# A change to a kernel

A Trainium2 kernel in Tile. Each change is traced through the code before it is run; then its result is given, and at the end why.

## The inputs

From the reference program:

~~~python
D_MODEL = 1024
BATCH = 1
SEQ = 256
DEPTH = 2
F32 = jnp.float32
GRID_W = 64
CTX_LEN = 256
N_BRANCH = 4
MIX_W = 512
HEAD_DIM = 64
RMS_EPS = 1e-6
HY_BANDS = 16
HY_EMB = 1 + 2 * HY_BANDS
HY_FFN = 64
HY_DECAY_TARGET = 1e-2
HY_SHORT_PCT = 0.3
HY_LONG_PCT = 1.5
RW_HEADS = MIX_W // HEAD_DIM
RW_DECAY_RANK = 64
RW_A_RANK = 64
RW_G_RANK = 128
RW_DECAY_SCALE = 0.606531
RW_GN_EPS = 64e-5
RW_SPLITS = (MIX_W, MIX_W, MIX_W, RW_DECAY_RANK, RW_DECAY_RANK, RW_A_RANK, RW_A_RANK, RW_G_RANK)
RW_IN = sum(RW_SPLITS)
S5_GROUP = 16
S5_GROUPS = MIX_W // S5_GROUP
S5_STATE = 64
S5_DT_MIN = 1e-3
S5_DT_MAX = 1e-1
GLA_HEADS = 4
GLA_DK = MIX_W // 2
GLA_DV = MIX_W
GLA_HK = GLA_DK // GLA_HEADS
GLA_HV = GLA_DV // GLA_HEADS
GLA_GATE_RANK = 16
GLA_GATE_NORM = 16.0
GLA_CHUNK = 64
GLA_SPLITS = (GLA_DK, GLA_DK, GLA_DV, GLA_DV, GLA_GATE_RANK, GLA_GATE_RANK)
GLA_IN = sum(GLA_SPLITS)
D_FF = 2816
N_EXPERTS = 8
TOP_K = 2
D_FF_EXPERT = 3584
MOE_BLOCK = 128
N_MOE = DEPTH // 2
~~~

The reference program's inputs, by name, type and shape:

~~~text
x: float32 [1, 256, 1024]
c: float32 [1, 1024]
ctx: float32 [1, 256, 1024]
c_ctx: float32 [1024]
ada_w: float32 [2, 1024, 6144]
ada_b: float32 [2, 6144]
norm_mix_g: float32 [2, 1024]
norm_ffn_g: float32 [2, 1024]
w_in: float32 [2, 1024, 9632]
hy_conv_w: float32 [2, 3, 1536]
hy_conv_b: float32 [2, 1536]
hy_f_w1: float32 [2, 33, 64]
hy_f_b1: float32 [2, 64]
hy_f_w2: float32 [2, 64, 64]
hy_f_b2: float32 [2, 64]
hy_f_w3: float32 [2, 64, 1024]
hy_f_b3: float32 [2, 1024]
hy_bias: float32 [2, 512]
rw_mu: float32 [2, 2, 1920]
rw_w0: float32 [2, 2, 512]
rw_w_up: float32 [2, 2, 64, 512]
rw_a0: float32 [2, 2, 512]
rw_a_up: float32 [2, 2, 64, 512]
rw_g_up: float32 [2, 128, 512]
rw_k_k: float32 [2, 512]
rw_k_a: float32 [2, 512]
rw_r_k: float32 [2, 8, 64]
rw_ln_g: float32 [2, 512]
rw_ln_b: float32 [2, 512]
s5_a_re: float32 [2, 2, 32, 64]
s5_a_im: float32 [2, 2, 32, 64]
s5_log_dt: float32 [2, 2, 32]
s5_b_re: float32 [2, 32, 64, 16]
s5_b_im: float32 [2, 32, 64, 16]
s5_c_re: float32 [2, 32, 16, 64]
s5_c_im: float32 [2, 32, 16, 64]
s5_d: float32 [2, 512]
s5_glu_w: float32 [2, 512, 512]
s5_glu_b: float32 [2, 512]
gla_gate_up: float32 [2, 2, 16, 256]
gla_gate_b: float32 [2, 2, 256]
gla_norm_g: float32 [2, 128]
w_branch: float32 [2, 4, 512, 1024]
w_out: float32 [2, 1024, 1024]
ffn_w1: float32 [1, 1024, 2816]
ffn_w3: float32 [1, 1024, 2816]
ffn_w2: float32 [1, 2816, 1024]
moe_router_w: float32 [1, 1024, 8]
moe_router_b: float32 [1, 8]
moe_w1: float32 [1, 8, 1024, 3584]
moe_w3: float32 [1, 8, 1024, 3584]
moe_w2: float32 [1, 8, 3584, 1024]
final_norm_g: float32 [1024]
~~~

## The kernel

This version passes the check below. Parts that the changes do not touch are left out, as marked.

~~~python
import math
from contextlib import ExitStack
import numpy as np
import concourse.bass as bass
import concourse.tile as tile
from concourse import mybir
F32 = mybir.dt.float32
FR = mybir.dt.float32r
I32 = mybir.dt.int32
U32 = mybir.dt.uint32
AF = mybir.ActivationFunctionType
OP = mybir.AluOpType
AX = mybir.AxisListType
PSUM = bass.MemoryType.PSUM
D = 1024
NL = 2
T = 256
TT = 2 * T
# ... lines 19 to 48 left out
def _win_table():
# ... lines 50 to 52 left out
    names += [f"gate{m}_{d}" for m in range(4) for d in range(8)]
# ... lines 54 to 64 left out
def host_arrays(inp):
# ... lines 66 to 70 left out
    cc = np.stack([a["c_ctx"], a["c"][0]], axis=1)
    out["cv"] = np.ascontiguousarray(cc.reshape(8, 128, 2).transpose(1, 0, 2))
# ... lines 73 to 78 left out
    for l in range(NL):
# ... lines 80 to 87 left out
        for j in range(4):
# ... lines 89 to 99 left out
            for d in range(8):
                put(f"gate{j}_{d}", C_GATE + j * D + d * 128)
# ... lines 102 to 150 left out
    for l in range(NL):
        for d in range(2):
            r = slice(64 * d, 64 * d + 64)
# ... lines 154 to 184 left out
def host_consts():
# ... lines 186 to 189 left out
    al = (s < t).astype(f)
# ... lines 191 to 193 left out
    mf = np.concatenate([al, rf], axis=1)
    mb = np.concatenate([al, rb], axis=1)
# ... lines 196 to 204 left out
    same = (s2 // 64) == (t2 // 64)
    sl, tl = s2 % 64, t2 % 64
    crf = ((sl <= tl).astype(f) - (sl <= 31).astype(f)) * same / 16
    cuf = (sl <= tl) * same / 16
    crb = ((sl >= tl).astype(f) - (sl >= 32).astype(f)) * same / 16
    cub = (sl >= tl) * same / 16
    lcf = (sl > tl) * same / 16
    lcb = (sl < tl) * same / 16
    c["glac"] = np.concatenate([crf, cuf, crb, cub, lcf, lcb, (sl <= tl) * same, (sl >= tl) * same],
                               axis=1).astype(f)
    n = np.arange(256)
    th = np.pi * (2 * n + 1) / 512.0
    ang = n[:, None] * th[None, :]
    C, S = np.cos(ang), np.sin(ang)
    ft = [M.reshape(2, 128, 256).transpose(1, 0, 2) for M in (C, S, C.T / 256.0, S.T / 256.0)]
    c["dft"] = np.ascontiguousarray(np.stack(ft, axis=1)).astype(f)
    t = (np.arange(256, dtype=f) / f(255))
    fr = np.linspace(1e-4, 15, 16, dtype=f)
    a = (f(2.0 * math.pi / 256) * np.arange(256, dtype=f))[:, None] * fr[None, :]
    c["hyz"] = np.ascontiguousarray(np.concatenate([t[:, None], np.cos(a), -np.sin(a)], axis=1).T).astype(f)
    rates = np.abs(np.linspace(math.log(1e-2) / 1.5, math.log(1e-2) / 0.3, 512, dtype=f))
    de = np.exp(-t[:, None] * rates[None, :]).astype(f)
    c["hydec"] = np.ascontiguousarray(de.reshape(2, 128, 512).transpose(1, 0, 2))
    s5c = np.zeros((128, 96), f)
    j = np.arange(8)
    s5c[:64, 0:8], s5c[64:, 0:8] = j, 7 - j
    s5c[:64, 8:16], s5c[64:, 8:16] = 8 - j, j + 1
    s5c[:, 16:80] = np.arange(64)
    q = np.arange(128) % 32
    s5c[:, 80:96] = (q[:, None] == np.arange(16)[None, :])
    c["s5c"] = s5c
    tr = (np.arange(128)[:, None] < np.arange(128)[None, :]).astype(f)
    c["moec"] = np.concatenate([tr, np.ones((128, 128), f), np.tile(np.arange(128, dtype=f), (128, 1)),
                                np.tile(np.arange(8, dtype=f), (128, 1))], axis=1)
    c["rwc"] = np.concatenate([mf, mb, bd, rst, np.concatenate([J, J], axis=0)], axis=1)
    return c
RWC = {"mf": (0, 128), "mb": (128, 128), "bd": (256, 128), "rst": (384, TT), "J": (384 + TT, 64)}
FQ = (((1, 0, 2, 1, 2, 0),) * 4, ((1, 0, 2, 1, 1, 0),) * 4)
WB = ((4, 3), (4, 4))
# ... lines 244 to 250 stand in the diff
        self.ctx, self.tc, self.nc, self.A, self.out = ctx, tc, tc.nc, A, out
        self.dumps, self.stop, self.log = dump, stop, None
        nc = tc.nc
        self.P = ctx.enter_context(tc.tile_pool(name="persist", bufs=1))
        self.PS = ctx.enter_context(tc.tile_pool(name="psum", bufs=1, space=PSUM))
        self.banks(mm=(0, 1, 2), mx=(3, 4, 5, 6, 7))
        self.s5bufs, self.hybufs = 1, 1
        P = self.P
        jpool = tc.tile_pool(name="jp", bufs=1)
        jp = jpool.__enter__().tile([128, 128], F32, name="jp")
        nc.gpsimd.iota(jp, pattern=[[1, 128]], base=0, channel_multiplier=-1, allow_small_or_imprecise_dtypes=True)
        self.identr = P.tile([128, 128], FR, name="ident")
        self.ident = self.identr.bitcast(F32)
        nc.vector.tensor_scalar(self.identr, jp, 0.0, None, op0=OP.is_equal)
        jpool.__exit__(None, None, None)
        self.ones = P.tile([128, 1], F32, name="ones")
        nc.vector.memset(self.ones, 1.0)
        self.eps = P.tile([128, 2], F32, name="eps")
        nc.vector.memset(self.eps[:, 0:1], 1e-6)
        nc.vector.memset(self.eps[:, 1:2], 64e-5)
    def phase(self, name):
        if self.log is not None:
            self.log.append((self.nc.get_next_instruction_name(), name))
    def rc(self, name):
        o, n = RWC[name]
        return self.rwc[:, o:o + n]
    def mark(self, name, ap):
        if self.dumps is not None and name in self.dumps:
            t = self.nc.dram_tensor("dbg_" + name, list(ap.shape), F32, kind="ExternalOutput").ap()
# ... lines 280 to 290 left out
        return self.ps("mm")
    def mx_ps(self):
        return self.ps("mx")
    def mm(self, out, lhsT, rhs, start=True, stop=True):
        return self.nc.tensor.matmul(out, lhsT, rhs, start=start, stop=stop, skip_group_check=True)
    def wsplit(self, src, cols=1024, pool=None, hi="a", lo="p", bufs=None):
        pool = pool or self.W
        out = []
        for o in range(0, cols, 512):
            n = min(512, cols - o)
            w = pool.tile([128, 512], F32, name="w", bufs=bufs or self.wb[0])
            self.nc.sync.dma_start(w[:, 0:n], src[:, o:o + n])
            wh = pool.tile([128, 512], FR, name="wh", bufs=self.wb[1])
            wl = pool.tile([128, 512], FR, name="wl", bufs=self.wb[1])
            self.split(w[:, 0:n], wh[:, 0:n], wl[:, 0:n], hi, lo)
# ... lines 306 to 309 left out
    def split(self, x, xh, xl, hi="a", lo="p"):
# ... lines 311 to 315 left out
        (nc.gpsimd if lo == "p" else nc.vector).tensor_tensor(xl, x, xh.bitcast(F32), op=OP.subtract)
        return xh, xl
    def mm3(self, out, wh, wl, xh, xl, start=True, stop=True):
        self.mm(out, wh, xh, start=start, stop=False)
        self.mm(out, wh, xl, start=False, stop=False)
        self.mm(out, wl, xh, start=False, stop=stop)
# ... lines 322 to 326 left out
    def ada(self, l, r, pool, ring="mx", nb=5):
# ... lines 328 to 346 left out
        row = pool.tile([128, 512], F32, name="adar", bufs=1)
# ... lines 348 to 351 left out
        for q in range(4):
            nc.tensor.transpose(mps[:, 128 * q:128 * q + 128], row[:, 128 * q:128 * q + 128], self.ident)
# ... lines 354 to 369 left out
    def norm(self, h, g, sc, sh, out, s0=0, lo=None, pool=None):
        nc = self.nc
        with ExitStack() as es:
            pl = es.enter_context(self.tc.tile_pool(name="normp", bufs=1))
            ts = slice(s0 * T, TT)
            ss = self.mx_ps()
# ... lines 376 to 379 left out
            rv = rs[:, 2 * s0:4]
            nc.scalar.activation(rv, ss[:, 2 * s0:4], AF.Sqrt, bias=self.eps[:, 0:1], scale=1.0 / D)
            nc.vector.reciprocal(rv, rv)
            bc = self.mx_ps()
            for t in range(2 * s0, 4):
                self.mm(bc[:, t * 128:t * 128 + 128], rs[:, t:t + 1].to_broadcast([128, 128]), self.ident)
# ... lines 386 to 393 left out
            nc.vector.scalar_tensor_tensor(am, sc, 1.0, g[:, :, None].to_broadcast([128, 8, 2]), op0=OP.add,
                                           op1=OP.mult)
            for k in range(8):
                for s in range(s0, 2):
                    sl = slice(s * T, s * T + T)
                    b = sh[:, k, s:s + 1]
                    if lo is None:
                        x = out[:, k]
                        nc.vector.scalar_tensor_tensor(x, h[s][:, k], am[:, k, s:s + 1], bc[:, sl], op0=OP.mult,
# ... lines 403 to 406 left out
                    nc.vector.scalar_tensor_tensor(x, h[s][:, k], am[:, k, s:s + 1], bc[:, sl], op0=OP.mult,
                                                   op1=OP.mult)
                    nc.scalar.activation(out[:, k, sl], x, AF.Identity, bias=b)
                    nc.vector.scalar_tensor_tensor(lo[:, k, sl], x, b, out[:, k, sl].bitcast(F32), op0=OP.add,
                                                   op1=OP.subtract)
    def proj(self, l, name, ts, lo="p"):
        p = self.mm_ps()
        w = self.wsplit(self.A["win"][l, WIN[name]], lo=lo)
# ... lines 415 to 427 left out
    def rwkv(self, l, dst, yo):
        nc, A, tc = self.nc, self.A, self.tc
        last = l == NL - 1
        full = slice(0, TT)
        ots = slice(T, TT) if last else full
        c0 = 2 if last else 0
        cc = range(c0, 4)
        q0, nq = 2 * c0, 8 - 2 * c0
        no = TT - ots.start
        V_, G_ = nc.vector, nc.gpsimd
        self.banks(mm=(0, 1), mx=(2, 3), bx=(4, 5, 6), po=(7,))
        with ExitStack() as es:
# ... lines 440 to 460 left out
            nc.scalar.activation(sgd, sgd, AF.Tanh, scale=0.5)
            V_.tensor_scalar(sgd, sgd, 0.5, 0.5, op0=OP.mult, op1=OP.add)
            Wt = R.tile([128, 16, 128], F32, name="Wz")
            G_.memset(Wt, 0.0)
            bd = self.rc("bd")
            def pre(i):
                self.phase(f"rw{l}.{i}.pre")
                up = R.tile([128, 3, 128], F32, name="rwup", bufs=2)
                nc.sync.dma_start(up, A["rw_up"][l].rearrange("p (z i c) -> p z i c", z=3, i=4)[:, :, i])
                kt = R.tile([128, TT], F32, name="kt")
                self.shift(self.proj(l, f"rwk{i}", full), full, 4 + i, kt)
                self.fill(self.early)
                vt = R.tile([128, TT], F32, name="vt")
                self.shift(self.proj(l, f"rwv{i}", full), full, 8 + i, vt)
                self.fill(self.early)
                rt = R.tile([128, no], F32, name="rt")
                self.shift(self.proj(l, f"rwr{i}", ots), ots, i, rt)
                self.fill(self.early)
                t_ = R.tile([128, TT], F32, name="t0")
                nc.scalar.activation(t_, kt, AF.Square, scale=self.v("rw_kk", i))
                p = self.mx_ps()
                self.mm(p, bd, t_)
                nkk = R.tile([128, TT], F32, name="nkk")
                nc.scalar.activation(t_, p, AF.Sqrt)
                V_.tensor_scalar(t_, t_, 1e-12, -1.0, op0=OP.max, op1=OP.mult)
                V_.reciprocal(t_, t_)
                V_.scalar_tensor_tensor(nkk, kt, self.v("rw_kk", i), t_, op0=OP.mult, op1=OP.mult)
                return up, kt, vt, rt, nkk
            nxt = pre(0)
# ... lines 490 to 496 stand in the diff
                    p = self.mm_ps()
                    self.mm(p, up[64 * d:64 * d + 64, 0], twd[64 * d:64 * d + 64, :])
                    lw = R.tile([128, TT], F32, name="t0")
                    nc.scalar.activation(lw, p, AF.Tanh, bias=hv[:, 4 * d + i:4 * d + i + 1], scale=0.5)
                    V_.tensor_scalar(lw, lw, -0.5 * RW_C, -0.5 * RW_C, op0=OP.mult, op1=OP.add)
                    cum = R.tile([128, TT], F32, name="t1")
                    way = slice(None, None, 1 - 2 * d)
                    V_.tensor_tensor_scan(cum[:, way], self.rc("rst"), lw[:, way], 0.0, OP.mult, OP.add)
                    PP = R.tile([128, 8, 65], F32, name="PP")
                    cv = cum.rearrange("p (c t) -> p c t", c=8)
                    if d == 0:
                        G_.memset(PP[:, :, 0:1], 1.0)
                        Pc, Pv, Pt = PP[:, :, 1:65], PP[:, :, 0:64], cv[:, :, 63]
                    else:
                        G_.memset(PP[:, :, 64:65], 1.0)
                        Pc, Pv, Pt = PP[:, :, 0:64], PP[:, :, 1:65], cv[:, :, 0]
                    nc.scalar.activation(Pc, cv, AF.Exp)
                    pt_ = R.tile([128, 8], F32, name="Pt", bufs=3)
                    nc.scalar.activation(pt_, Pt, AF.Exp)
                    Pi = R.tile([128, TT], F32, name="Pi")
                    nc.scalar.activation(Pi, cum, AF.Exp, scale=-1.0)
                    p = self.mm_ps()
                    self.mm(p, up[64 * d:64 * d + 64, 1], sad[64 * d:64 * d + 64, :])
                    ta = R.tile([128, TT], F32, name="t2")
                    nc.scalar.activation(ta, p, AF.Tanh, bias=hv[:, 8 + 4 * d + i:8 + 4 * d + i + 1], scale=0.5)
                    kd = R.tile([128, TT], F32, name="t3")
                    V_.tensor_scalar(kd, ta, hv[:, 16 + i:17 + i], hv[:, 20 + i:21 + i], op0=OP.mult, op1=OP.add)
                    V_.tensor_mul(kd, kd, kt)
                    if d == 0:
                        G_.tensor_copy(ks, kd[:, ots])
                    else:
                        G_.tensor_add(ks, ks, kd[:, ots])
                    V_.scalar_tensor_tensor(ta, ta, 1.0, nkk, op0=OP.add, op1=OP.mult)
                    BK = R.tile([128, 4, 4, 64], F32, name="BK")
                    def ch(x):
                        v_ = x.rearrange("p (a b t) -> p a b t", a=4, b=2)
                        return v_ if d == 0 else v_[:, :, :, ::-1]
                    rv = (lambda x: x) if d == 0 else (lambda x: x[:, :, ::-1])
# ... lines 535 to 544 stand in the diff
                        for c in range(4):
                            cix = 4 * q + c
                            nc.tensor.transpose(pt[:, c * 128:c * 128 + 128],
                                                BK[:, cix // 2, 2 * (cix % 2):2 * (cix % 2) + 2, :], self.ident)
                        nc.scalar.activation(bkt[:, 4 * q:4 * q + 4, :], pt, AF.Copy)
# ... lines 550 to 556 stand in the diff
                    if d == 0:
                        for c2 in range(4):
                            nc.tensor.transpose(pt[:, c2 * 128:c2 * 128 + 128], vt[:, c2 * 128:c2 * 128 + 128],
                                                self.ident)
                        ev, od = 0, 64
                    else:
                        for o in range(2):
                            sl = slice(64 * o, 64 * o + 64)
                            self.mm(pt[sl], self.rc("J")[sl], FV[0][sl, 1 - o:8:2])
                        ev, od = 64, 0
# ... lines 567 to 598 stand in the diff
                        for h in range(2):
# ... lines 600 to 606 stand in the diff
                self.phase(f"rw{l}.{i}.inv")
                bv = R.tile([128, no], F32, name="bv")
                V_.scalar_tensor_tensor(ks, rt, self.v("rw_rk", i), ks, op0=OP.mult, op1=OP.mult)
                p = self.mx_ps()
                self.mm(p[:, ots], bd, ks)
                V_.tensor_mul(bv, p[:, ots], vt[:, ots])
                Ai = R.tile([128, 32, 32], F32, name="Ai")
                Xi = R.tile([128, 32, 32], F32, name="Xi")
# ... lines 615 to 625 stand in the diff
                for s in range(31):
                    n, m = 31 - s, s + 1
                    pv = Pr[:, 0:n * m].rearrange("p (a b) -> p a b", a=n)
                    V_.tensor_mul(pv, Ai[:, s + 1:32, s:s + 1].to_broadcast([128, n, m]),
                                  Xi[:, s:s + 1, 0:m].to_broadcast([128, n, m]))
                    V_.tensor_add(Xi[:, s + 1:32, 0:m], Xi[:, s + 1:32, 0:m], pv)
                xt = Pr.rearrange("p (t s) -> p t s", t=32)
                V_.transpose(Pr, xf)
                for q in range(4):
                    sl = slice(32 * q, 32 * q + 32)
                    nc.scalar.activation(Wt[sl, :, sl].rearrange("p s t -> p t s"), xt[sl, :, 0:16], AF.Copy)
                while self.early:
                    self.fill(1)
                if i == 0:
                    y = dst()
                self.fill(FQ[l][i][2])
                if i < 3:
                    nxt = pre(i + 1)
                self.phase(f"rw{l}.{i}.fil")
                self.fill(FQ[l][i][5])
                po = self.ps("po")
                EV, GG, ZZ = [], [], []
                self.phase(f"rw{l}.{i}.b0")
                for d in range(2):
                    Ev = R.tile([128, 4, 2, 64], F32, name="Ev", tag="O" if d else "Ev")
                    EV.append(Ev)
                    B_, fv = BB[d], FV[d]
                    for q in range(2):
                        py = self.ps("bx")
                        pv = py.rearrange("p (s c) -> p s c", s=4)
                        for s in range(4):
                            self.mm(pv[:, s, :], Wt[:, 8 * d + 4 * q + s, :], B_[:, 4 * q + s, :], start=(s == 0),
# ... lines 658 to 663 left out
                        for s in range(4):
                            for o in (0, 64):
                                self.mm(p2v[o + 32:o + 64, s, :], U2[o:o + 32, d, 4 * q + s, :], y1[o:o + 32, s, :])
                        V_.tensor_copy(y2[32:64], p2v[32:64])
                        nc.scalar.activation(y2[96:128], p2v[96:128], AF.Copy)
                        for s in range(4):
                            for o in (32, 96):
                                sl = slice(o, o + 32)
                                self.mm(pv[sl, s, :], Wt[sl, 8 * d + 4 * q + s, sl], y2[sl, s, :], start=False,
# ... lines 673 to 676 left out
                        nc.scalar.activation(fv[0:64, 4 * q:4 * q + 4:2], fvv[0:64], AF.Copy)
                        V_.tensor_copy(fv[64:128, 4 * q + 1:4 * q + 4:2], fvv[64:128])
                for d in range(2):
                    GT = R.tile([128, 8, 128], F32, name="GT", tag=("S1" if d else "S0") if last else "Ai" if d else "Pr")
                    GG.append(GT)
                    Ev, bkt = EV[d], BKT[d]
                    for par in range(2):
                        pt = self.ps("bx")
                        o = 64 * par
                        self.mm(pt.rearrange("p (c k) -> p c k", c=4), self.identr,
                                self.identr[:, None, :].to_broadcast([128, 4, 128]), start=True, stop=False)
                        for c2 in range(4):
                            tgt = pt[:, c2 * 128:c2 * 128 + 128]
                            self.mm(tgt, Ev[o:o + 64, c2], bkt[o:o + 64, 2 * c2 + par, :], start=False)
                        V_.tensor_mul(GT[:, par:8:2, :], pt.rearrange("p (c k) -> p c k", c=4),
                                      bd[:, None, :].to_broadcast([128, 4, 128]))
                self.fill(FQ[l][i][3])
                self.phase(f"rw{l}.{i}.b1")
                orders = ((0, 1, 2, 3, 4, 5, 6, 7), (3, 2, 1, 0, 7, 6, 5, 4))
                for d in range(2):
                    Z = R.tile([128, 8, 128], F32, name="Z", tag="Z" if d else "Z0" if last else "Xi")
                    G_.memset(Z[:, orders[d][0], :], 0.0)
                    ZZ.append(Z)
                for n in range(7):
                    for d in range(2):
                        Z, c, cn = ZZ[d], orders[d][n], orders[d][n + 1]
                        pz = self.ps("bx")
                        self.mm(pz[:, 0:128], BKT[d][:, c, :], FV[d][:, c], start=True, stop=(n == 0))
                        if n:
                            self.mm(pz[:, 0:128], GG[d][:, c, :], Z[:, c, :], start=False)
                        V_.tensor_scalar(Z[:, cn, :], pz[:, 0:128], PT[d][:, c:c + 1], None, op0=OP.mult)
                for d in range(2):
                    Ev, Z, fv, sr, ar = EV[d], ZZ[d], FV[d], SG[d], AR[d]
                    re = R.tile([128, nq, 64], F32, name="re", bufs=2)
                    for par in range(2):
                        pt = self.ps("bx")
                        o = 64 * par
                        for c2 in cc:
                            for h in range(2):
                                self.mm(pt[64 * h:64 * h + 64, c2 * 64:c2 * 64 + 64],
# ... lines 717 to 723 stand in the diff
                            tgt = po[hs, 64 * c:64 * c + 64]
                            self.mm(tgt, fv[:, c, h, :], sr[:, 2 * (c // 2) + h - q0, c % 2, :],
                                    start=(d == 0 and c == q0), stop=False)
                            self.mm(tgt, Z[hs, c, hs], re[hs, c - q0, :], start=False, stop=(d == 1 and c == 7))
                self.fill(FQ[l][i][4])
                self.phase(f"rw{l}.{i}.fin")
                O = R.tile([128, TT], F32, name="O")
                nc.scalar.activation(O[:, ots], po[:, ots], AF.Copy)
                pm = self.ps("bx")
                self.mm(pm[:, ots], bd, O[:, ots])
                V_.scalar_tensor_tensor(O[:, ots], pm[:, ots], -1.0 / 64, O[:, ots], op0=OP.mult, op1=OP.add)
                sq = R.tile([128, TT], F32, name="gsq", tag="Ev")
                nc.scalar.activation(sq[:, ots], O[:, ots], AF.Square)
                pm = self.ps("bx")
                self.mm(pm[:, ots], bd, sq[:, ots])
                nc.scalar.activation(sq[:, ots], pm[:, ots], AF.Sqrt, bias=self.eps[:, 1:2], scale=1.0 / 64)
                V_.reciprocal(sq[:, ots], sq[:, ots])
                V_.scalar_tensor_tensor(O[:, ots], O[:, ots], self.v("rw_lng", i), sq[:, ots], op0=OP.mult,
                                        op1=OP.mult)
                V_.scalar_tensor_tensor(O[:, ots], O[:, ots], self.v("rw_lnb", i), bv, op0=OP.add, op1=OP.add)
                pg = self.ps("bx")
                self.mm(pg[:, ots], up[:, 2], sgd)
                V_.tensor_mul(y[:, i, ots.start - yo:TT - yo], O[:, ots], pg[:, ots])
        self.banks(mm=(0, 1, 2), mx=(3, 4, 5, 6, 7))
        return y
    def gla(self, l, dst, yo):
        nc, A, tc = self.nc, self.A, self.tc
        last = l == NL - 1
        full, lat = slice(0, TT), slice(T, TT)
        ots = lat if last else full
# ... lines 754 to 757 left out
        with ExitStack() as es:
# ... lines 759 to 773 left out
            p = self.proj(l, "glagd", full, lo="v")
# ... lines 775 to 778 left out
            for t in range(4):
                p = self.mx_ps()
# ... lines 781 to 788 left out
            for i in range(2):
                p = self.proj(l, f"glak{i}", full, lo="v")
                evac(kt[:, i], p)
            for i in range(2):
                p = self.proj(l, f"glaq{i}", ots, lo="v")
                evac(qt[:, i], p, 0.125, 1 if last else 0)
            vt = R.tile([128, 4, 512], F32, name="gv")
            for i in range(4):
                p = self.proj(l, f"glav{i}", full, lo="v")
                vf = R2.tile([128, TT], F32, name="gvf")
                evac(vf, p)
                p = self.mx_ps()
                for t in range(4):
                    nc.tensor.transpose(p[:, t * 128:t * 128 + 128], vf[:, t * 128:t * 128 + 128], self.ident)
                nc.scalar.activation(vt[:, :, i * 128:i * 128 + 128], p.rearrange("p (t f) -> p t f", t=4), AF.Copy)
            kT = R.tile([128, 4, 2, 128], F32, name="gkT")
            for i in range(2):
                p = self.mx_ps()
                for t in range(4):
                    nc.tensor.transpose(p[:, t * 128:t * 128 + 128], kt[:, i, t * 128:t * 128 + 128], self.ident)
                nc.scalar.activation(kT[:, :, i, :], p.rearrange("p (t d) -> p t d", t=4), AF.Copy)
            kL = R.tile([128, 4, 2, 256], F32, name="gkL")
            for t in range(4):
                p = self.mx_ps()
# ... lines 813 to 816 left out
                nc.vector.tensor_mul(kL[:, t], kL[:, t],
                                     kT[:, t].rearrange("p i f -> p (i f)")[:, None, :].to_broadcast([128, 2, 256]))
# ... lines 819 to 824 left out
            for i in range(2):
                EE, QQ, SS, KK = [], [], [], []
                for d in range(2):
                    E = R2.tile([128, 4, 2, 128], F32, name="gE", bufs=2)
                    En = R2.tile([128, 4, 128], F32, name="gEn", bufs=1)
                    for q in range(2):
                        p = self.mx_ps()
# ... lines 832 to 839 left out
                    nc.vector.tensor_mul(qq[:, t0:4], E[:, t0:4],
                                         qt[:, i].rearrange("p (t f) -> p t f", t=4)[:, t0:4, None, :].to_broadcast(
# ... lines 842 to 846 left out
                    for par in range(2):
                        p = self.mx_ps()
                        o = 64 * par
# ... lines 850 to 866 left out
                for h in range(2):
                    o = 64 * h
                    for d in range(2):
                        p = self.mx_ps()
# ... lines 871 to 873 left out
                        nc.vector.copy_predicated(scz[h, d][:, t0:4],
                                                  msk[:, None, :].to_broadcast([128, nt, 128]),
# ... lines 876 to 878 left out
                    po = self.mx_ps()
                    for t in tts:
# ... lines 881 to 883 left out
                        for par in range(2):
                            c = 2 * t + par
                            for d in range(2):
                                if c == (0 if d == 0 else 3):
                                    continue
                                self.mm(tgt[64 * par:64 * par + 64], QQ[d][o:o + 64, t, 1, 64 * par:64 * par + 64],
# ... lines 890 to 893 left out
            for i in range(4):
                p = self.proj(l, f"glag{i}", ots, lo="v")
# ... lines 896 to 905 left out
            nc.vector.tensor_mul(Ot[:, t0:4].rearrange("p t h f -> p (t h) f"),
                                 Ot[:, t0:4].rearrange("p t h f -> p (t h) f"),
                                 st[:, 0:n16][:, :, None].to_broadcast([128, n16, 128]))
            for h in range(4):
                p = self.mx_ps()
                for t in tts:
                    nc.tensor.transpose(p[:, t * 128:t * 128 + 128], Ot[:, t, h, :], self.ident)
# ... lines 913 to 941 left out
    def s5(self, l, y, yo):
# ... lines 943 to 946 left out
        ots = slice(T, TT) if last else slice(0, TT)
        V_, G_ = nc.vector, nc.gpsimd
        with ExitStack() as es:
# ... lines 950 to 953 left out
            par = R.tile([128, 3, 32], F32, name="s5par")
            nc.scalar.dma_start(par, A["s5p"][l])
# ... lines 956 to 961 left out
            are, aim, ldt = par[:, 0], par[:, 1], par[:, 2]
# ... lines 963 to 966 left out
            with tc.tile_pool(name="s50", bufs=1) as Q:
# ... lines 968 to 982 left out
                pt = Q.tile([128, 32, 16], F32, name="s5pt")
                pm = Q.tile([128, 32, 16], F32, name="s5pm")
                jx = cst[:, 0:16][:, None, :].to_broadcast([128, 32, 16])
                G_.tensor_mul(pm, zr[:, :, None].to_broadcast([128, 32, 16]), jx)
# ... lines 987 to 991 left out
                G_.tensor_mul(pt, red[:, :, None].to_broadcast([128, 32, 16]), jx)
                pk = Q.tile([128, 32, 16], F32, name="s5pk")
                self.rr(pt, pk)
                self.sincos(pt, pw[:, 1], pw[:, 0])
                G_.tensor_mul(pw[:, 0], pw[:, 0], pm)
                G_.tensor_mul(pw[:, 1], pw[:, 1], pm)
# ... lines 998 to 1014 left out
                G_.memset(FB[:, :, 32, :], 0.0)
                fr_b, fi_b = [f[:, :, None].to_broadcast([128, 32, 16]) for f in (fre, fim)]
                V_.tensor_mul(FB[:, 0, 0:32], fr_b, bcB[:, 0])
                G_.tensor_mul(pt, fi_b, bcB[:, 1])
                V_.tensor_sub(FB[:, 0, 0:32], FB[:, 0, 0:32], pt)
                V_.tensor_mul(FB[:, 1, 0:32], fr_b, bcB[:, 1])
                G_.tensor_mul(pk, fi_b, bcB[:, 0])
# ... lines 1022 to 1024 left out
                for g4 in range(8):
                    p = self.mx_ps()
                    for g in range(4):
                        self.nc.tensor.transpose(p[0:64, g * 128:g * 128 + 128], Vt[:, 4 * g4 + g], self.ident)
# ... lines 1029 to 1032 left out
            Q = es.enter_context(tc.tile_pool(name="s52", bufs=1))
            NB = self.s5bufs
# ... lines 1035 to 1037 left out
            kk = slice(cl, 64)
            for b in range(4):
# ... lines 1040 to 1042 left out
                pd = [self.ps("pd") for _ in range(2)]
                for hb in range(2):
                    gs = slice(8 * b + 4 * hb, 8 * b + 4 * hb + 4)
                    def outer(o, c, kind, eng, src):
                        eng.tensor_mul(o, pw[:, c, gs, kind:kind + 8][:, :, :, None].to_broadcast(sh),
                                       src[:, :, None, :].to_broadcast(sh))
# ... lines 1049 to 1055 left out
                    outer(f4(tmp), 1, 0, G_, bcC[:, 1, gs])
# ... lines 1057 to 1059 left out
                    outer(f4(tmp), 1, 0, G_, bcC[:, 0, gs])
# ... lines 1061 to 1071 left out
                    outer(f4(tmp), 1, 8, G_, FB[:, 1, gs])
# ... lines 1073 to 1075 left out
                    outer(f4(tmp), 1, 8, G_, FB[:, 0, gs])
# ... lines 1077 to 1079 left out
                    for c in range(2):
                        p = self.mx_ps()
                        for g in range(4):
                            nc.tensor.transpose(p[:, g * 128:g * 128 + 128], WB[:, c, g], self.ident)
# ... lines 1084 to 1086 left out
                    p = self.mx_ps()
# ... lines 1088 to 1097 left out
                    G_.tensor_mul(ph, rd8[:, gs][:, :, None].to_broadcast([128, 4, 64]),
                                  cst[:, 16:80][:, None, :].to_broadcast([128, 4, 64]))
# ... lines 1100 to 1102 left out
                    nc.scalar.activation(D0, r8[:, gs][:, :, None].to_broadcast([128, 4, 64]), AF.Copy)
                    G_.memset(D0[:, :, 0:1], 0.0)
                    Z = Q.tile([128, 2, 4, 64], F32, name="s5Z", bufs=SB[l].get("Z", 1))
                    ta = Q.tile([128, 2, 4, 64], F32, name="s5a", bufs=SB[l].get("a", 1))
                    G_.memset(Z[:, :, :, 0:1], 0.0)
                    a_, z_ = slice(0, 63), slice(1, 64)
                    for c in range(2):
                        V_.tensor_mul(Z[:, c, :, z_], X[:, c, :, a_], cs_t[:, :, z_])
                        G_.tensor_mul(ta[:, c, :, z_], X[:, 1 - c, :, a_], sn_t[:, :, z_])
# ... lines 1112 to 1121 left out
                    for c in range(2):
                        V_.tensor_mul(u1[:, c, :, kk], S[:, c, :, kk], cs_t[:, :, kk])
                        G_.tensor_mul(u2[:, c, :, kk], S[:, 1 - c, :, kk], sn_t[:, :, kk])
# ... lines 1125 to 1137 left out
                gb = slice(8 * b, 8 * b + 8)
# ... lines 1139 to 1165 left out
                for th in range(2):
                    p = self.ps("ot")
                    for t in range(4):
                        nc.tensor.transpose(p[0:64, t * rr_:t * rr_ + rr_],
                                            g2[0:rr_, (4 * th + t) * 64:(4 * th + t) * 64 + 64],
                                            self.ident[0:rr_, 0:rr_])
# ... lines 1172 to 1190 left out
    def hyena(self, l, y, yo):
        nc, A, tc = self.nc, self.A, self.tc
        last = l == NL - 1
        ots = slice(T, TT) if last else slice(0, TT)
        s0 = 1 if last else 0
        ns = 2 - s0
        with ExitStack() as es:
# ... lines 1198 to 1201 left out
            with tc.tile_pool(name="hy0", bufs=1, side="right") as Q:
# ... lines 1203 to 1223 left out
                hs = Q.tile([128, 2, 2, 512], F32, name="hys")
                for n in range(2):
# ... lines 1226 to 1235 left out
                    nc.gpsimd.tensor_add(hs[:, n, 0], hf[0], hf[1])
                    nc.gpsimd.tensor_sub(hs[:, n, 1], hf[0], hf[1])
                    yield
                for kt in range(2):
                    for b in range(2):
                        p = self.ps("hx")
                        for n in range(2):
                            self.mm(p, dft[:, b, n, kt * 128:kt * 128 + 128], hs[:, n, b], start=(n == 0),
# ... lines 1244 to 1247 left out
            def conv(name, i, ct, out):
                p = self.proj(l, f"hy{name}{i}", ots, lo="v")
# ... lines 1250 to 1256 left out
            for i in range(4):
                cs = slice(i * 128, i * 128 + 128)
# ... lines 1259 to 1267 left out
                for t in range(2 * s0, 4):
                    nc.tensor.transpose(p[:, t * 128:t * 128 + 128], v_[:, t * 128:t * 128 + 128], self.ident)
                nc.scalar.activation(uT[:, s0:2], p.rearrange("p (s n f) -> p s n f", s=2, n=2)[:, s0:2], AF.Copy)
                Yf = R2.tile([128, 2, 2, 2, 128], F32, name="hyY")
                for kt in range(2):
                    p = self.ps("hx")
                    U = p.rearrange("p (b s c) -> p b s c", b=2, s=2)[:, :, s0:2]
                    for b in range(2):
                        for n in range(2):
                            self.mm(U[:, b], dft[:, b, n, kt * 128:kt * 128 + 128], uT[:, s0:2, n], start=(n == 0),
# ... lines 1278 to 1281 left out
                    for m, kb in ((m1, Kb), (m2, Kb[:, ::-1])):
                        nc.vector.tensor_mul(m[:, :, s0:2], U, kb[:, :, None, :].to_broadcast([128, 2, ns, 128]))
# ... lines 1284 to 1297 left out
    def fill(self, n):
        for _ in range(n):
# ... lines 1300 to 1305 left out
    def fillers(self, l, gd, gs):
        nc = self.nc
        if l == 0:
            with self.tc.tile_pool(name="adap", bufs=1, side="right") as pool:
# ... lines 1310 to 1313 left out
        ts = slice(T if l == NL - 1 else 0, TT)
        for m in (1, 3, 0, 2):
            for d in range(8):
                p = self.proj(l, f"gate{m}_{d}", ts)
# ... lines 1318 to 1321 left out
    def branch(self, l, m, y, gd, acc, first, pool):
# ... lines 1323 to 1329 left out
        for d2 in range(4):
            w = self.wsplit(A["wbr"][l, m, d2])
            for e in range(2):
# ... lines 1333 to 1335 left out
                p = self.mx_ps()[:, 0:n]
# ... lines 1337 to 1343 left out
    def merge(self, l, acc, gt1, h, pool):
# ... lines 1345 to 1350 left out
        al = pool.tile([128, 8, n], FR, name="mal")
        for k in range(8):
            self.split(acc[:, k], ah[:, k], al[:, k], lo="v")
        for d in range(8):
            w = self.wsplit(A["wout"][l, d], pool=pool, bufs=12)
            p = self.mm_ps()[:, 0:n]
            for k in range(8):
                self.mm3(p, *self.wk(w, k), ah[:, k], al[:, k], k == 0, k == 7)
            for s in range(s0, 2):
                sl = slice((s - s0) * T, (s - s0) * T + T)
                nc.vector.scalar_tensor_tensor(h[s][:, d], p[:, sl], gt[:, d, s:s + 1], h[s][:, d], op0=OP.mult,
                                               op1=OP.add)
                self.square(h[s], s, d)
    def ffn(self, h, hh, hl, gt2):
        nc, A, tc = self.nc, self.A, self.tc
        NF = DFF // 128
        with ExitStack() as es:
            R = es.enter_context(tc.tile_pool(name="ff1", bufs=1))
            G = [R.tile([128, NF, TT], FR, name=f"ffg{b}") for b in range(2)]
            for f in range(NF):
                p = [self.mm_ps(), self.mx_ps()]
# ... lines 1372 to 1379 left out
                self.split(th, G[0][:, f], G[1][:, f], hi="v", lo="v")
                if f > 1:
                    self.fill(1)
            for d in range(8):
# ... lines 1384 to 1390 left out
                for s in range(2):
                    sl = slice(s * T, s * T + T)
                    nc.vector.scalar_tensor_tensor(h[s][:, d], p[:, sl], gt2[:, d, s:s + 1], h[s][:, d],
                                                   op0=OP.mult, op1=OP.add)
                    self.square(h[s], s, d)
    def moe(self, h, hf, gt2, hd, hfs):
        nc, A, tc = self.nc, self.A, self.tc
        with ExitStack() as es:
# ... lines 1399 to 1407 left out
            nc.vector.tensor_add(lg, p[:, 0:16].rearrange("p (t e) -> p t e", t=2),
                                 rb[:, None, :].to_broadcast([128, 2, 8]))
# ... lines 1410 to 1452 left out
    def moe_pass(self, h, gt2, base, hf, q, G, slots, hfs=None):
        nc, A, tc = self.nc, self.A, self.tc
        with ExitStack() as es:
# ... lines 1456 to 1470 left out
            def halve(t):
                if t < 2 * len(srcs):
# ... lines 1473 to 1475 left out
                    parts[t] = self.split(x, wh, wl, lo="v")
# ... lines 1477 to 1481 left out
            if base:
                src = hf
                hf = ts.enter_context(tc.tile_pool(name=f"mt{base}", bufs=1, side="right")).tile([128, 8, T], F32,
                                                                                               name="mhf")
                nc.scalar.dma_start(hf, src)
            for b in range(2):
                for t in range(2):
                    p = self.mx_ps()
                    for k in range(4):
                        nc.tensor.transpose(p[:, k * 128:k * 128 + 128],
                                            hf[:, 4 * b + k, t * 128:t * 128 + 128], self.ident)
                    cs = slice(b * 512, b * 512 + 512)
# ... lines 1494 to 1509 left out
            def gather(Pm):
                for k in range(8):
                    for z, (src, ring) in enumerate(((hh, "mx"), (hl, "py"))):
                        p = self.ps(ring)
                        for t in range(2):
                            self.mm(p, src[:, t, k * 128:k * 128 + 128], Pm[:, t].rearrange("p e s -> p (e s)"),
# ... lines 1516 to 1521 left out
            def scatter(pr):
                p = self.mx_ps()
                for j in range(2):
                    e = 2 * pr + j
                    for t in range(2):
# ... lines 1527 to 1529 left out
                        nc.tensor.transpose(p[:, j * T + t * 128:j * T + t * 128 + 128], Pg, self.ident)
                nc.scalar.activation(PT[:, 2 * pr:2 * pr + 2].rearrange("p e t -> p (e t)"), p, AF.Copy)
# ... lines 1532 to 1537 left out
            def hidden(n, g):
                p = self.mx_ps()
                for j in range(4):
                    nc.tensor.transpose(p[:, j * 128:j * 128 + 128], g[:, j * 128:j * 128 + 128], self.ident)
# ... lines 1542 to 1549 left out
            def combine(pr, Ys, d2):
                p = self.mx_ps()
                for j in range(2):
                    ds = slice((2 * d2 + j) * 128, (2 * d2 + j) * 128 + 128)
                    for z in range(2):
                        self.mm(p[:, j * T:j * T + T], Ys[z][:, ds], PT[:, 2 * pr + z], start=(z == 0), stop=(z == 1))
                for j in range(2):
# ... lines 1557 to 1559 left out
                    if pr == 3:
# ... lines 1561 to 1566 left out
            for e in range(NE):
                for i in range(84):
# ... lines 1569 to 1573 left out
                    if i < 56:
# ... lines 1575 to 1578 left out
                        for k in range(k0, k0 + 2):
                            cs = slice(512 * (k - k0), 512 * (k - k0) + 512)
                            self.mm3(pp[b], X[0][:, k, e % 4], X[1][:, k, e % 4], wh[:, cs], wl[:, cs], k == 0, k == 7)
                    else:
                        f = i - 56
                        if f == 0:
                            old, py = pp, [self.ps("py"), self.ps("py")]
                        for c in range(2):
                            cs = slice(512 * c, 512 * c + 512)
# ... lines 1588 to 1608 left out
        return self.stop is None or not self.only or nm in self.only
    def run(self):
# ... lines 1611 to 1619 left out
        mods = self.mods = [[] for _ in range(NL)]
        hs = ExitStack()
        Hc = hs.enter_context(tc.tile_pool(name="hres", bufs=1, side="right"))
# ... lines 1623 to 1630 left out
        with tc.tile_pool(name="ada0", bufs=1) as pl:
            self.phase("ada0")
            for _ in self.ada(0, 0, pl, nb=20):
                pass
        for l in range(NL):
# ... lines 1636 to 1643 left out
            with ExitStack() as es:
# ... lines 1645 to 1649 left out
                self.norm(h, self.v("g_mix"), m0[:, 8:16], m0[:, 0:8], self.hh, lo=self.hl)
                if last:
                    nc.scalar.dma_start(hd, h[1])
                hs.close()
                if self.dumps and f"hn{l}" in self.dumps:
                    t = self.nc.dram_tensor(f"dbg_hn{l}", [128, 8, TT], F32, kind="ExternalOutput").ap()
                    with tc.tile_pool(name="dbg", bufs=1) as db:
# ... lines 1657 to 1661 left out
                side = dict(bufs=1, side="right")
# ... lines 1663 to 1667 left out
                def br(nm, m, y, where):
# ... lines 1669 to 1674 left out
                    with tc.tile_pool(name="brp", **where) as B_:
                        self.branch(l, m, y, gd, acc, new, B_)
# ... lines 1677 to 1699 left out
                with tc.tile_pool(name="ys5", bufs=1) as YS:
# ... lines 1701 to 1713 left out
                Hc = hs.enter_context(tc.tile_pool(name="hres", bufs=1, side="right"))
                self.sqp = Hc
                h = [None if s < s0 else Hc.tile([128, 8, T], F32, name=f"h{s}") for s in range(2)]
                for s in range(s0, 2):
                    for k in range(2):
                        src = hd if last else xT[:, :, s * T:s * T + T]
                        nc.scalar.dma_start(h[s][:, 4 * k:4 * k + 4], src[:, 4 * k:4 * k + 4])
                if last:
# ... lines 1722 to 1729 left out
                    self.MW = hs.enter_context(tc.tile_pool(name="mow", bufs=MWB, side="right"))
                with tc.tile_pool(name="mg", bufs=1) as mg:
# ... lines 1732 to 1742 left out
            with ExitStack() as es:
                F_ = es.enter_context(tc.tile_pool(name="ffh", bufs=1))
                if not last:
                    hh = F_.tile([128, 8, TT], FR, name="fhh")
                    hl = F_.tile([128, 8, TT], FR, name="fhl")
                    self.norm(h, self.v("g_ffn"), m2[:, 0:8], m1[:, 8:16], hh, lo=hl)
# ... lines 1749 to 1758 left out
                else:
                    hfs = ExitStack()
                    hf = hfs.enter_context(tc.tile_pool(name="hfp", bufs=1, side="right")).tile([128, 8, T], F32,
# ... lines 1762 to 1771 left out
        hs.close()
# ... lines 1773 to 1775 left out
        t.only = only
# ... lines 1777 to 1796 left out
~~~

## The check

Each version is built for the chip and then run in the instruction-level simulator with its race detector on. The run must end, and the outputs must be finite and agree with the reference within bounds. A version can fail by a data race, a semaphore race, a deadlock, NaN or inf, wrong values, a read of memory that it has not written, or a refusal by the build. The simulator fills memory that was never written with NaN and refuses most reads of bytes that still belong to an earlier tile. Tile gives a tile its slot at its first write; tiles of one tag take their slots in the order in which the code first writes them, while other ready work may be reordered; a deadlock over slots is found when the kernel is built.

## Change 1, to the kernel above

~~~diff
--- before.py
+++ after.py
@@ -244,7 +244,7 @@
 MWB = 6
 MSB = 5
 AHEAD = 3
-NB = (dict(ar=3, bkt=3, B_=2, fv=3, sr=3), dict(ar=3, bkt=4, B_=3, fv=4, sr=3))
+NB = (dict(ar=3, bkt=3, B_=2, fv=3, sr=3), dict(ar=3, bkt=3, B_=3, fv=3, sr=3))
 SB = ({}, dict(ph=2, sc=2, BT=2))
 class Trunk:
     def __init__(self, ctx, tc, A, out, dump=None, stop=None):
@@ -490,7 +490,7 @@
             for i in range(4):
                 up, kt, vt, rt, nkk = nxt
                 ks = R.tile([128, no], F32, name="ksum")
-                U = R.tile([128, 2, 8, 64], F32, name="U")
+                U = R.tile([128, 2, 8, 2, 64], F32, name="U")
                 SG, AR, BKT, BB, FV, PT = [], [], [], [], [], []
                 for d in range(2):
                     self.phase(f"rw{l}.{i}.f{d}")
@@ -535,10 +535,15 @@
                     V_.scalar_tensor_tensor(ta, ta, -0.5, Pi, op0=OP.mult, op1=OP.mult)
                     V_.tensor_copy(BK[:, :, 0:4:3, :], ch(ta))
                     V_.tensor_mul(BK[:, :, 1:3, :], ch(kd), ch(Pi))
-                    al = R.tile([128, 8, 64], F32, name="al")
-                    G_.tensor_mul(al, rv(nkk.rearrange("p (c t) -> p c t", c=8)), rv(Pv))
-                    ar = R.tile([128, nq, 64], F32, name="ar", bufs=NB[l]["ar"])
-                    V_.tensor_mul(ar, rt.rearrange("p (c t) -> p c t", t=64), Pc[:, q0:8])
+                    alr = R.tile([128, 8 + nq, 64], F32, name="ar", bufs=NB[l]["ar"])
+                    ck = rv(nkk.rearrange("p (c t) -> p c t", c=8))
+                    if q0:
+                        G_.tensor_mul(alr[:, 0:q0], ck[:, 0:q0], rv(Pv)[:, 0:q0])
+                    al2 = alr[:, q0:].rearrange("p (c z b) t -> p c z b t", z=2, b=2)
+                    ar = al2[:, :, 1]
+                    two = (lambda x: x.rearrange("p (c b) t -> p c b t", b=2))
+                    G_.tensor_mul(al2[:, :, 0], two(ck[:, q0:]), two(rv(Pv)[:, q0:]))
+                    V_.tensor_mul(ar, two(rt.rearrange("p (c t) -> p c t", t=64)), two(Pc[:, q0:8]))
                     bkt = R.tile([128, 8, 128], F32, name="bkt", bufs=NB[l]["bkt"])
                     for q in range(2):
                         pt = self.mx_ps()
@@ -550,7 +555,7 @@
                     B_ = R.tile([128, 8, 128], F32, name="B_", bufs=NB[l]["B_"])
                     pt = self.mx_ps()
                     for c2 in range(4):
-                        nc.tensor.transpose(pt[:, c2 * 128:c2 * 128 + 128], al[:, 2 * c2:2 * c2 + 2, :], self.ident)
+                        nc.tensor.transpose(pt[:, c2 * 128:c2 * 128 + 128], al2[:, c2 - c0, 0] if c2 >= c0 else alr[:, 2 * c2:2 * c2 + 2], self.ident)
                     nc.scalar.activation(B_[:, :, 0:64], pt.rearrange("p (s k) -> p s k", s=8), AF.Copy)
                     fv = R.tile([128, 8, 2, 64], F32, name="fv", bufs=NB[l]["fv"])
                     pt = self.mx_ps()
@@ -567,32 +572,23 @@
                     ptv = pt.rearrange("p (c h v) -> p c h v", c=4, h=2)
                     nc.scalar.activation(fv[64:128, 0:8:2], ptv[ev:ev + 64], AF.Copy)
                     nc.scalar.activation(fv[0:64, 1:8:2], ptv[od:od + 64], AF.Copy)
-                    sa = R.tile([128, 8, 64], F32, name="sa")
                     sr = R.tile([128, nq, 2, 64], F32, name="sr", bufs=NB[l]["sr"])
                     o = 0 if d == 0 else 128
                     mka, mkr = self.rwc[:, o:o + 64], self.rwc[:, o + 64:o + 128]
-                    pa = [self.mx_ps().rearrange("p (c b t) -> p c b t", c=4, b=2) for _ in range(2)]
                     for c2 in range(4):
+                        w = 2 if c2 >= c0 else 1
+                        pa = self.mx_ps()[:, 0:256 * w].rearrange("p (h b z t) -> p h b z t", h=2, b=2, z=w)
                         for par in range(2):
+                            c = 2 * c2 + par
                             for h in range(2):
                                 hs = slice(64 * h, 64 * h + 64)
-                                self.mm(pa[h][:, c2, par], BK[hs, c2, 2 * par:2 * par + 2, :], al[hs, 2 * c2 + par, :])
-                    for h in range(2):
-                        for par in range(2):
-                            b, k = slice(64 * par, 64 * par + 64), slice(64 - 64 * par, 128 - 64 * par)
-                            V_.tensor_mul(U[b, d, h:8:2], pa[h][b, :, par],
-                                          mka[b][:, None, :].to_broadcast([64, 4, 64]))
-                            V_.tensor_mul(sa[k, h:8:2], pa[h][k, :, par],
-                                          mka[k][:, None, :].to_broadcast([64, 4, 64]))
-                    pr = [self.mx_ps().rearrange("p (c b t) -> p c b t", c=4, b=2) for _ in range(2)]
-                    for c2 in cc:
-                        for par in range(2):
-                            for h in range(2):
-                                hs = slice(64 * h, 64 * h + 64)
-                                self.mm(pr[h][:, c2, par], BK[hs, c2, 2 * par:2 * par + 2, :], ar[hs, 2 * c2 + par - q0, :])
-                    for h in range(2):
-                        V_.tensor_mul(sr[:, h:nq:2], pr[h][:, c0:4],
-                                      mkr[:, None, None, :].to_broadcast([128, 4 - c0, 2, 64]))
+                                self.mm(pa[:, h, par], BK[hs, c2, 2 * par:2 * par + 2, :],
+                                        al2[hs, c2 - c0, :, par] if w == 2 else alr[hs, c, :])
+                        V_.tensor_mul(U[:, d, 2 * c2:2 * c2 + 2], pa[:, :, :, 0],
+                                      mka[:, None, None, :].to_broadcast([128, 2, 2, 64]))
+                        if w == 2:
+                            V_.tensor_mul(sr[:, 2 * c2 - q0:2 * c2 - q0 + 2], pa[:, :, :, 1],
+                                          mkr[:, None, None, :].to_broadcast([128, 2, 2, 64]))
                     pt = self.mx_ps()
                     ptv = pt.rearrange("p (s v) -> p s v", s=8)
                     for c2 in range(4):
@@ -600,7 +596,7 @@
                             for par in range(2):
                                 kr = 64 * (1 - par)
                                 self.mm(ptv[64 * par:64 * par + 64, 2 * c2 + h, :],
-                                        sa[kr:kr + 64, 2 * c2 + h, :], fv[kr:kr + 64, 2 * c2 + par, h, :])
+                                        U[kr:kr + 64, d, 2 * c2 + h, par], fv[kr:kr + 64, 2 * c2 + par, h, :])
                     nc.scalar.activation(B_[:, :, 64:128], ptv, AF.Copy)
                     self.fill(3 if self.early else FQ[l][i][d])
                     SG.append(sr), AR.append(ar), BKT.append(bkt), BB.append(B_), FV.append(fv), PT.append(pt_)
@@ -615,11 +611,11 @@
                 Pr = R.tile([128, 1024], F32, name="Pr")
                 for q in range(4):
                     b = q % 2
-                    src = U[32 * q:32 * q + 32, :, :, 32 * b:32 * b + 32].rearrange("p d s t -> p t (d s)")
+                    src = U[32 * q:32 * q + 32, :, :, q // 2, 32 * b:32 * b + 32].rearrange("p d s t -> p t (d s)")
                     V_.transpose(Ai[32 * q:32 * q + 32], src[:, :, None, :].to_broadcast([32, 32, 2, 16]))
                 U2 = R.tile([128, 2, 8, 32], F32, name="U2")
                 for o in (0, 64):
-                    G_.tensor_copy(U2[o:o + 32], U[o:o + 32, :, :, 32:64])
+                    G_.tensor_copy(U2[o:o + 32], U[o:o + 32, :, :, o // 64, 32:64])
                 G_.memset(Xi, 0.0)
                 xf = Xi.rearrange("p a b -> p (a b)")
                 G_.memset(xf[:, 0:1024:33], 1.0)
@@ -717,7 +713,7 @@
                                         Ev[o:o + 64, c2, h], sr[o:o + 64, 2 * c2 + h - q0, par, :])
                         V_.tensor_add(re[:, par:nq:2],
                                       pt[:, c0 * 64:256].rearrange("p (c t) -> p c t", t=64),
-                                      ar[:, par:nq:2, :])
+                                      ar[:, :, par])
                     for c in range(q0, 8):
                         for h in range(2):
                             hs = slice(64 * h, 64 * h + 64)
~~~

### Trace

1. Hunks in order.
- H1: layer 1 `bufs` of `bkt` and `fv` go from 4 to 3.
- H2: `U` grows from [128,2,8,64] to [128,2,8,2,64], 4 KiB to 8 KiB per partition.
- H3: `al` and `ar` merge into `alr` [128,8+nq,64] under tag "ar"; `al2` and `ar` are views; GpSimd writes z=0, VectorE writes z=1.
- H4: the transposes into `pt` read `al2` or `alr`.
- H5: `sa` is removed; `pa[0..1]` and `pr[0..1]` give way to one "mx" PSUM tile per `c2`, holding both `h`; `U` and `sr` are written from it.
- H6: the stationary operand `sa` becomes `U[kr:kr+64, d, 2*c2+h, par]`.
- H7: reads of `U` gain the index `q // 2` and `o // 64`.
- H8: `ar[:, par:nq:2, :]` becomes `ar[:, :, par]`.

2. H1, slots. `bkt` and `fv` are made once per `d`, two per `i`; `bkt` is last read in the b1 loop and `fv` in the `po` loop of the same `i`. Two are live together, so 3 slots suffice. `pre(i + 1)` makes neither. Layer 0 already has 3. No slot cycle arises.

3. H3, shapes. Layer 0: c0=0, q0=0, nq=8, `alr` has 16 rows, `al2` is [128,4,2,2,64]. Layer 1: c0=2, q0=4, nq=4, `alr` has 12 rows; rows 0:4 take chunks 0..3; `alr[:, 4:]` has 8 rows, `al2` is [128,2,2,2,64]. `two(ck[:, 4:])` is [128,2,2,64], equal to `al2[:, :, 0]`. `rt` has `no`=256 columns, 4 chunks, giving [128,2,2,64] for `ar`. Every row of `alr` is written before it is read. The two engines write disjoint bytes. Both GpSimd operands stay in SBUF.

4. Slots of tag "ar". `alr` is now first written by GpSimd and last read in `V_.tensor_add(re...)` of the same `i`. Two live of 3; the tile for (i+1, d=1) needs the slot of (i, d=0), whose readers come earlier in program order. That closes.

5. H4. Layer 0, c2=0: `al2[:, 0, 0]` is rows 0,1 of `alr`, chunks 0,1, contiguous 128 elements. c2=3: rows 12,13, chunks 6,7. Layer 1, c2=1: `alr[:, 2:4]`; c2=2: rows 4,5, chunks 4,5. These are the same data as the old `al[:, 2*c2:2*c2+2]`.

6. H5, values. For w=2, `pa` spans 512 columns laid out (h,b,z,t). `pa[:, h, par]` is 128 contiguous columns at 256h+128par. The moving operand `al2[hs, c2-c0, :, par]` is [64,2,64]: z=0 is al chunk 2c2+par, z=1 is ar of the same chunk. For w=1 the output is 64 columns at 128h+64par with `alr[hs, c, :]`. `self.mm` defaults to `start=True`, each column range is written once, and data outside a matmul's output are kept. `U[:, d, 2*c2:2*c2+2]` receives (h, par, t), so `U[p, d, 2c2+h, par]` equals the old `pa[h][p, c2, par]` times `mka`. `sr[:, 2*c2-q0+h, par]` matches the old `sr[:, h:nq:2]`. Layer 1, c2=3: rows 2:4 of `sr`, inside nq=4. Each VectorE op has one PSUM input.

7. H6 to H8, indices. Old `sa[k, 2c2+h]` held par on partitions 64-64par onward, which is `kr`; the new read takes `U[kr.., d, 2c2+h, par]`, the same values, written in step 6 for this `d`. Old `U` held par on partitions 64par onward: q=0,1 give par 0 and q=2,3 give par 1, which is `q // 2`; `o // 64` likewise. In H7 the merge `(d s)`: d steps 1024 elements, s steps 128 with count 8, and 8×128=1024, so the merge holds. `ar[:, :, par]` is [128,nq/2,64], chunks q0+par, q0+par+2, as before. The indices all agree.

8. Space. Layer 0: `U` +4 KiB, "ar" 3×4 against 3×2 KiB, +6; `al` and `sa` −4; net +6 KiB. Layer 1: +4, "ar" 3×3 against 3×1, +6; −4; `bkt` −4, `fv` −4; net −2 KiB. Tags are shared over the pool per layer call. The other allocations are left out, so the total cannot be formed.

9. H5, neighbours on TensorE. The inner loop issues, for c2=0, par=0:
- h=0: `BK[0:64, ...]` stationary, `al2[0:64, ...]` moving, output `pa[:, 0, 0]`, columns 0:128, partitions 0..127.
- h=1: `BK[64:128, ...]`, `al2[64:128, ...]`, output `pa[:, 1, 0]`, columns 256:384, partitions 0..127.
- par=1 repeats this with columns 128:256 and 384:512.
K is 64. The Trainium skill, "TensorE: Matmul & The Clock Gate", says the row of the tile position follows the operands' start partition and that matmuls in distinct row groups run concurrently. So h=0 is row tile 0 and h=1 is row tile 64, issued back to back.

10. Do these two writes share a bank and quadrant? `pa` is a slice of one `mx_ps()` tile of 512 fp32 columns, one 2 KiB bank. M is 128 (`BK[hs, c2, 2*par:2*par+2, :]` is 2×64), so both cover all four quadrants. The Trainium skill, "PSUM — Partial Sum Buffer", states that different row tiles may not access one bank at the same time, that software must synchronise them, and that two such writes of one tiling mode into one bank and quadrant raise the collision error, with disjoint columns no excuse. Tile gives two TensorE instructions queue order only. No data dependency links the h=0 and h=1 matmuls, and no printed line puts a wait between them.

11. What the removed block did. `pa = [self.mx_ps() ... for _ in range(2)]` and `pr[h]` gave each `h` its own tile, and two live tiles never share a bank. That separation goes with the block.

12. Do other printed loops already mix row tiles in one bank in the same way? The H6 loop alternates `kr` 64 and 0 but writes partitions 64par onward, different quadrants. The `J` matmuls write `pt[sl]` by half. The `p2v` and `Wt` loops write quadrants tied to their row tile. The `GT` and `re` loops take a fresh "bx" tile per `par`. The `po` loop alternates a K=128 matmul with K=64 ones that write `po[hs]`, again separate quadrants per row tile. None has two disjoint row tiles writing the same quadrants back to back; the new loop is the first.

13. Weighing. Shapes, values and slots close in steps 2 to 7. Layer 0 grows 6 KiB; a refusal for space is possible and would come first, but the printed lines do not show it. The conflict of steps 9 to 11 is present on every trip, first at l=0, i=0, d=0, c2=0, par=0. The forecast is a PSUM bank conflict between the h=0 and h=1 matmuls into `pa`.

Verdict before the run: it fails with a data race (chance of passing: 17 in 100).

### Result

The version failed with a data race.

~~~text
PsumBankConflict: PSUM bank conflict (core 0): PE WRITE(bank3_763) and the earlier PE WRITE(bank3_763) both use PSUM bank 0, partitions 0-31, and nothing orders them: the earlier instruction is PE instruction #254 and engine PE is only synchronized with PE instructions through #247. PSUM collision: two Tensor Engine matmuls from different row tiles (stationary operands at SBUF partitions 0 and 64, tiling mode 64x128) write the same PSUM bank quadrant (partitions 0-127 and 0-127) without ordering. The PE array runs different row tiles of one tiling mode concurrently; on trn2 this is NRT error 1004 (PSUM_COLLISION) at 4 or more fp32 columns per matmul and silently wrong sums at 1-2 columns.
Prior Instruction I-764 :  PE Matmult wait:S[Activation_49]>=69 out=[dt.float32@bank3_763_set:[[512, 128], [1, 128]]] in=[dt.float32@ar_731_set:[[1024, 64], [128, 2], [1, 64]], dt.float32@BK_727_set:[[1024, 64], [1, 128]]] start_tensor_calc=True stop_tensor_calc=True tile_size=(64, 128) tile_position=(0, 0) 
Current Instruction I-765 :  PE Matmult out=[dt.float32@bank3_763_set+256:[[512, 128], [1, 128]]] in=[dt.float32@ar_731_set+65536:[[1024, 64], [128, 2], [1, 64]], dt.float32@BK_727_set+65536:[[1024, 64], [1, 128]]] start_tensor_calc=True stop_tensor_calc=True tile_size=(64, 128) tile_position=(64, 0) 
~~~

## Trying a fix

Steps 9 to 11 already found this: I-764 is the h=0 matmul, SBUF partition 0, and I-765 the h=1 matmul, partition 64, at column 256 of the same `bank3_763`. Each `h` needs its own PSUM tile again; two `c2` per tile keep the merged z layout.

~~~diff
--- before.py
+++ after.py
@@ -576,18 +576,21 @@
                     o = 0 if d == 0 else 128
                     mka, mkr = self.rwc[:, o:o + 64], self.rwc[:, o + 64:o + 128]
-                    for c2 in range(4):
-                        w = 2 if c2 >= c0 else 1
-                        pa = self.mx_ps()[:, 0:256 * w].rearrange("p (h b z t) -> p h b z t", h=2, b=2, z=w)
-                        for par in range(2):
-                            c = 2 * c2 + par
-                            for h in range(2):
-                                hs = slice(64 * h, 64 * h + 64)
-                                self.mm(pa[:, h, par], BK[hs, c2, 2 * par:2 * par + 2, :],
-                                        al2[hs, c2 - c0, :, par] if w == 2 else alr[hs, c, :])
-                        V_.tensor_mul(U[:, d, 2 * c2:2 * c2 + 2], pa[:, :, :, 0],
-                                      mka[:, None, None, :].to_broadcast([128, 2, 2, 64]))
-                        if w == 2:
-                            V_.tensor_mul(sr[:, 2 * c2 - q0:2 * c2 - q0 + 2], pa[:, :, :, 1],
-                                          mkr[:, None, None, :].to_broadcast([128, 2, 2, 64]))
+                    for cp in range(2):
+                        w = 2 if 2 * cp >= c0 else 1
+                        pa = [self.mx_ps()[:, 0:256 * w].rearrange("p (c b z t) -> p c b z t", c=2, b=2, z=w)
+                              for _ in range(2)]
+                        for c2 in range(2 * cp, 2 * cp + 2):
+                            for par in range(2):
+                                c = 2 * c2 + par
+                                for h in range(2):
+                                    hs = slice(64 * h, 64 * h + 64)
+                                    self.mm(pa[h][:, c2 - 2 * cp, par], BK[hs, c2, 2 * par:2 * par + 2, :],
+                                            al2[hs, c2 - c0, :, par] if w == 2 else alr[hs, c, :])
+                        for h in range(2):
+                            V_.tensor_mul(U[:, d, 4 * cp + h:4 * cp + 4:2], pa[h][:, :, :, 0],
+                                          mka[:, None, None, :].to_broadcast([128, 2, 2, 64]))
+                            if w == 2:
+                                V_.tensor_mul(sr[:, 4 * cp + h - q0:4 * cp + 4 - q0:2], pa[h][:, :, :, 1],
+                                              mkr[:, None, None, :].to_broadcast([128, 2, 2, 64]))
                     pt = self.mx_ps()
                     ptv = pt.rearrange("p (s v) -> p s v", s=8)
~~~

Each bank now receives one row tile, and a reused bank waits for its VectorE reads. A pair of `c2` fills at most 512 columns per `h`, and both live tiles fit the two "mx" banks. In layer 1, c0=2 makes `w` uniform within each pair. The failing version was built and ran, so SBUF space is not the risk. What remains is a hidden fault in layer 1, whose w=1 path has not yet been simulated. Chance of passing: 87 in 100.

The patched version passed the check.

The run confirms that the patched kernel builds, raises no PSUM conflict and ends with outputs that agree with the reference; it goes through both layers, the w=1 path of layer 1 included. It was not run on a chip. The two "mx" banks are read from the printed `self.banks(...)` call; `ps` itself is left out, and the run that passed bears the reading out. The patch cures the fault. It keeps the merged `alr` and the single masked `U`; the mask multiplies now wait for a pair of `c2` instead of one. No hunk was tested alone, and the printed lines show no other place to mend.

## Why change 1 failed

The rule comes from the Trainium skill, "PSUM — Partial Sum Buffer": different row tiles may not access one bank at once, software must keep them apart, and two such writes of one tiling mode into one bank and quadrant raise error 1004 at 4 or more fp32 columns. With 128 columns per matmul here, a chip would meet this error too (not run). Before the change, `pa[h]` and `pr[h]` gave each `h` its own PSUM tile.

The trace in hindsight. Steps 9 to 11 decided it, and they hold. Step 10 took `mx_ps()` as 512 fp32 columns although `ps` is left out; the message's `[[512, 128], ...]` confirms it. Step 12 rested partly on left-out lines: the output slice of the `re` matmuls is printed, but parts of the b0 loops are not. Step 8's space doubt is settled, since the build accepted the kernel. The failing run stopped at the conflict and so did not check the values of steps 3 to 7. The patched version keeps the views and indices of steps 3 to 5 and 7, fills the same entries of `U` and `sr` as step 6 through other slices, and agrees with the reference in the simulator.

To carry over. When a change merges PSUM tiles, check whether matmuls from different row tiles of one tiling mode (K=64 operands that start at SBUF partitions 0 and 64 here) now write the same bank and the same 32-partition quadrants with no wait between them. Disjoint columns do not help; row tiles of one tiling mode that would write the same quadrants each need a PSUM bank of their own, or a wait or an explicit drain between their writes.
